# A change to a kernel

A Trainium2 kernel in raw Bass. Each change is traced through the code before it is run; then its result is given, and at the end why.

## The inputs

From the reference program:

~~~python
D_MODEL = 1024
BATCH = 1
SEQ = 256
DEPTH = 4
DEC_BATCH = 8
DEC_SEQ = 1
PAST_LEN = 256
PAGE_SIZE = 128
N_MIXERS = 3
N_RET_LAYERS = (DEPTH + 2) // 3
N_POOL_LAYERS = (DEPTH + 1) // 3
N_ATT_LAYERS = DEPTH // 3
RET_HEADS = 4
RET_DK = D_MODEL // RET_HEADS
RET_DV = 2 * D_MODEL // RET_HEADS
RET_CHUNK = 128
RET_IN = 2 * RET_HEADS * RET_DK + 2 * RET_HEADS * RET_DV
POOL_WINDOWS = (2, 4, 8, 16)
POOL_GROUPS = len(POOL_WINDOWS)
POOL_GW = D_MODEL // POOL_GROUPS
POOL_PREV = max(POOL_WINDOWS) - 1
ATT_GROUPS = ((128, 1), (512, 4), (2048, 16))
ATT_HEADS = 16
ATT_DH = D_MODEL // ATT_HEADS
ATT_IN = len(ATT_GROUPS) * 3 * ATT_HEADS * ATT_DH
FFN_HIDDEN = ((8 * D_MODEL + 3 * 256 - 1) // (3 * 256)) * 256
NORM_EPS = 1e-6
GN_EPS = 1e-5
NEG_INF = -1e30
kernel_name = 'hybrid_retention_pool_dilated_decoder_step'
_drawn_inputs = setup_inputs
def setup_inputs(seed: int = 0) -> dict:
    key = jax.random.key(seed)
    ks = jax.random.split(key, 16)
    d = D_MODEL
    def nrm(k, shape, scale=1.0):
        return jax.random.normal(k, shape, jnp.float32) * scale
    wb = [min(w, PAST_LEN) for (w, _) in ATT_GROUPS]
    return {
        'x_prompt': nrm(ks[0], (BATCH, SEQ, d)),
        'x_sample': nrm(ks[1], (DEC_BATCH, DEC_SEQ, d)),
        'state_ret': nrm(ks[2], (N_RET_LAYERS, DEC_BATCH, RET_HEADS, RET_DK, RET_DV)),
        'state_pool': nrm(ks[3], (N_POOL_LAYERS, DEC_BATCH, POOL_PREV, d)),
        'cache_kv_g0': nrm(ks[4], (N_ATT_LAYERS, DEC_BATCH, wb[0], 2, ATT_HEADS, ATT_DH)),
        'cache_kv_g1': nrm(ks[5], (N_ATT_LAYERS, DEC_BATCH, wb[1], 2, ATT_HEADS, ATT_DH)),
        'cache_kv_g2': nrm(ks[6], (N_ATT_LAYERS, DEC_BATCH, wb[2], 2, ATT_HEADS, ATT_DH)),
        'norm_gains': 1.0 + nrm(ks[7], (DEPTH, 4, d), 0.05),
        'w_in_ret': nrm(ks[8], (N_RET_LAYERS, d, RET_IN), d ** -0.5),
        'w_out_ret': nrm(ks[9], (N_RET_LAYERS, RET_HEADS * RET_DV, d), (RET_HEADS * RET_DV) ** -0.5),
        'w_grp_pool': nrm(ks[10], (N_POOL_LAYERS, POOL_GROUPS, POOL_GW, POOL_GW), POOL_GW ** -0.5),
        'scale_pool': 1.0 + nrm(ks[11], (N_POOL_LAYERS, d), 0.1),
        'w_in_attn': nrm(ks[12], (N_ATT_LAYERS, d, ATT_IN), d ** -0.5),
        'w_out_attn': nrm(ks[13], (N_ATT_LAYERS, d, d), d ** -0.5),
        'w_ffn_in': nrm(ks[14], (DEPTH, d, 2 * FFN_HIDDEN), d ** -0.5),
        'w_ffn_out': nrm(ks[15], (DEPTH, FFN_HIDDEN, d), FFN_HIDDEN ** -0.5),
    }
def setup_inputs(seed=0):
    import zlib
    import numpy as np
    out = dict(_drawn_inputs(seed))
    spreads = {}
    factors = {}
    for name, (base, spread) in spreads.items():
        noise = np.random.default_rng([zlib.crc32(name.encode()), seed]).standard_normal(out[name].shape)
        drawn = base * np.exp(spread * noise) if base else spread * noise
        out[name] = __import__('jax').numpy.asarray(drawn.astype(out[name].dtype))
    for name, factor in factors.items():
        out[name] = (out[name] * factor).astype(out[name].dtype)
    return out
~~~

## The kernel

This version passes the check below. Parts that the changes do not touch are left out, as marked.

~~~python
from contextlib import ExitStack
import numpy as np
import concourse.bass as bass
from concourse import mybir
F32 = mybir.dt.float32
F32R = mybir.dt.float32r
ALU = mybir.AluOpType
ACT = mybir.ActivationFunctionType
AX = mybir.AxisListType
P = 128
D = 1024
SEQ = 256
DECB = 8
T = SEQ + DECB
TH = T // 2
KD = D // P
# ... lines 17 to 22 left out
WINDOWS = (2, 4, 8, 16)
PREV = 15
EPS_RMS, EPS_GN = 1e-6, 1e-5
GAMMA = [1.0 - 2.0 ** (-5 - h) for h in range(RH)]
UC = 256
UMAX = 8 * UC
RAW = 3
SPL = 3
# ... lines 31 to 36 left out
def shape_tables():
# ... lines 38 to 42 left out
    lg = np.log1p(-np.exp2(-5.0 - np.arange(RH)))
    n = np.arange(P)
    ret = np.zeros((P, RET_TAB), np.float32)
    for h in range(RH):
        d = n[None, :] - n[:, None]
        ret[:, h * P:(h + 1) * P] = np.where(d >= 0, np.exp(np.maximum(d, 0) * lg[h]), 0.0) / 16.0
        ret[:, (RH + h) * P:(RH + h + 1) * P] = np.exp((P + d) * lg[h]) / 16.0
        for c in range(2):
# ... lines 51 to 59 stand in the diff
    for back in range(2):
        for g, (w, dil) in enumerate(GROUPS):
            dist = back * P + n[:, None] - n[None, :]
            ok = (dist >= 0) & (dist % dil == 0) & (dist // dil <= w // dil)
            att[:, at:at + P] = np.where(ok, dist * (s[g, 0] / s[0, 0]), 1e32)
# ... lines 65 to 67 left out
    b_new = np.full((P, AH), -1e30)
# ... lines 69 to 81 left out
def trunk(nc, io):
# ... lines 83 to 89 left out
    where = {}
    for sub in range(N_SUB):
# ... lines 92 to 115 left out
        else:
            wi, wo = rows(w_in_attn[0]), rows(w_out_attn[0])
            for quad in range(4):
                for g in range(3):
                    for kind in range(3):
                        c = (g * 3 + kind) * D + quad * UC
# ... lines 122 to 126 left out
    size = [int(np.prod(u.shape[1:])) for u in units]
    on_pool = []
    for sub in range(N_SUB):
        end = where[sub + 1, "in"] if sub + 1 < N_SUB else NU
# ... lines 131 to 137 stand in the diff
    lo_count = [sum(on_pool[v] == on_pool[u] for v in range(u + 1)) for u in range(NU)]
    pair_at = {}
    npair = 0
    for sub in range(N_SUB):
# ... lines 142 to 144 left out
        elif sub // 2 % 3 == 0:
            npair += 24
        elif sub // 2 % 3 == 2:
# ... lines 148 to 151 left out
    POOL_SUB, ATT_SUB = 2, 4
# ... lines 153 to 165 left out
    with ctx:
        def sb(name, shape, dt=F32, stack=ctx):
            return stack.enter_context(nc.sbuf_tensor(name, shape, dt))
        def sem(name):
            return ctx.enter_context(nc.semaphore(name))
        acc = ctx.enter_context(nc.psum_tensor("acc", [P, 4, 512], F32))
        mix = ctx.enter_context(nc.psum_tensor("mix", [P, 4, 512], F32))
        raw = sb("raw", [P, RAW, UMAX])
        w_hi = sb("w_hi", [P, SPL, UMAX], F32R)
        w_lo = sb("w_lo", [P, SPL, UMAX], F32R)
        xT = sb("xT", [P, KD, T])
        y = sb("y", [P, KD, T])
        sq = sb("sq", [P, KD, T])
        g_hi_all = sb("g_hi", [P, KD, T + DECB], F32R)
        g_lo_all = sb("g_lo", [P, KD, T + DECB], F32R)
# ... lines 181 to 183 left out
        gains = sb("gains", [P, KD, 18])
        std = sb("std", [P, T])
        rstd_post = sb("rstd_post", [P, T])
        rstd_pre = sb("rstd_pre", [P, T])
        warm = sb("warm", [P, 1])
        ident, ones = tbase[:, 0:P], tbase[:, P:2 * P]
        eps_rms, eps_gn = tbase[:, 2 * P:2 * P + 1], tbase[:, 2 * P + 1:2 * P + 2]
# ... lines 191 to 197 left out
        with ExitStack() as s:
# ... lines 199 to 212 left out
            q_diag = sb("q_diag", [P, 2, 2, DECB * DECB], F32, s)
            gsq = sb("gsq", [P, 4, T], F32, s)
            grstd = sb("grstd", [P, T], F32, s)
# ... lines 216 to 224 stand in the diff
            pout = sb("pout", [PREV + DECB, D], F32, s)
        with ExitStack() as s:
            tatt = sb("tatt", [P, ATT_TAB], F32, s)
# ... lines 228 to 255 left out
        dP, dst = sq[0:32, 6, 0:UC], sq[0:32, 7, 2 * P:2 * P + 4]
# ... lines 257 to 295 left out
        unit_done, half_done, acc_read = sem("unit_done"), sem("half_done"), sem("acc_read")
        init_turned, init_read = sem("init_turned"), sem("init_read")
        dve_step = sem("dve_step")
        y_squared, y_gained, post_summed = sem("y_squared"), sem("y_gained"), sem("post_summed")
        ao_hi_ready, ao_lo_ready = sem("ao_hi_ready"), sem("ao_lo_ready")
        stat, std_ready, rstd_halved, rstd_spread = (
            sem("stat"), sem("std_ready"), sem("rstd_halved"), sem("rstd_spread"))
        x_new, g_hi_ready, g_lo_ready = sem("x_new"), sem("g_hi_ready"), sem("g_lo_ready")
        x_squared, pre_summed = sem("x_squared"), sem("pre_summed")
# ... lines 305 to 317 left out
        g_silu = sem("g_silu")
        gn_sum, gn_mu, gn_cent, gn_sq, gn_var, gn_std, gn_out = (
            sem("gn_sum"), sem("gn_mu"), sem("gn_cent"), sem("gn_sq"), sem("gn_var"),
# ... lines 321 to 328 stand in the diff
        row_turned, row_evac, kv_stored = sem("row_turned"), sem("row_evac"), sem("kv_stored")
        new_k_in, new_v_in = sem("new_k_in"), sem("new_v_in")
        row_stored = [sem(f"row_stored{i}") for i in range(2)]
# ... lines 332 to 338 left out
            dpv_read = (sem("qb_done"), sem("qb_read"), sem("ds_ready"), sem("ds_turned"), sem("dmax_ready"),
                        sem("dp_exp"), sem("drl_ready"), sem("dp_ready"), sem("dpt_done"), sem("dpt_ready"), sem("dpv_done"),
                        sem("dpv_read"))
# ... lines 342 to 347 stand in the diff
            return acc[:, 2, :] if c else mix[:, 1, :]
        block = ctx.enter_context(nc.Block())
        @block.sync
        def _(sp):
            def cache_piece(quad, kv, g):
                buf, landed = ((kc, kc_in), (vc, vc_in))[kv]
                cols = slice(quad * UC, (quad + 1) * UC)
                if g == 0:
                    src = cache0[0].rearrange("b w t h e -> w b t (h e)")[:, :, kv, cols]
                    sp.dma_start(buf[:, :, 0, :], src).then_inc(landed, 16)
                elif g == 1:
                    src = cache1[0].rearrange("b (w s) t h e -> w b s t (h e)", s=4)[:, :, 0, kv, cols]
                    sp.dma_start(buf[0:64, :, 1, :], src).then_inc(landed, 16)
                else:
                    src = cache2[0].rearrange("b (w s) t h e -> w b s t (h e)", s=16)[:, :, 0, kv, cols]
                    sp.dma_start(buf[64:80, :, 1, :], src).then_inc(landed, 16)
            def att_rows(m):
                quad, g, kind = m // 9, m % 9 // 3, m % 3
                sp.wait_ge(row_evac, 2 * (m // 3) + kind)
                cols = slice(quad * UC, (quad + 1) * UC)
                if kind == 2:
                    out = kv_p[g][0, 0].rearrange("w t h e -> w t (h e)")[:, 1, cols]
                    src = avrow[:, quad % 2, g]
                    if g == 0:
                        src = src[:, 1, :]
                    else:
                        out = out.rearrange("(c p) n -> p c n", p=P)
                    sp.dma_start(out, src).then_inc(row_stored[quad % 2], 16)
                sout = kv_s[g][0, :, 0].rearrange("b t h e -> b t (h e)")[:, kind - 1, cols]
                sp.dma_start(sout, srow[:, g, kind - 1, :]).then_inc(srow_stored[quad % 2], 16)
            sp.dma_start(x_rows[:, :, 0:D // 2], x_half[:, :, 0:D // 2]).then_inc(in_x, 16)
            for u in range(NU):
# ... lines 380 to 400 left out
                if u >= RAW:
                    v = u - RAW
                    sp.wait_ge(lo_by_pool if on_pool[v] else lo_by_dve, lo_count[v])
# ... lines 404 to 406 left out
            for half in range(2):
                cols = slice(512 * half, 512 * half + 512)
                sp.wait_ge(fin_by_act, 2 * half + 2)
                sp.dma_start(y_sample.rearrange("b s d -> (b s) d")[:, cols], srows_out[:, cols]).then_inc(stored, 16)
                sp.wait_ge(fin_by_dve, half + 1)
# ... lines 412 to 415 left out
        def _(act):
            A = nc.scalar.activation
            def hi(u):
                if u >= NU:
                    return
                act.wait_ge(raw_landed[u % RAW], 16 * (u // RAW + 1))
                if u >= SPL:
                    act.wait_ge(unit_done, u - SPL + 1)
# ... lines 424 to 429 stand in the diff
                        A(g_hi[:, k, :], xT[:, k, :], ACT.Copy,
                          scale=gains[:, k, 4 * (sub // 2) + kind:4 * (sub // 2) + kind + 1])\
# ... lines 432 to 447 stand in the diff
                pair = pair_at[sub, "out"] + p
                if p < 3:
                    act.wait_ge(acc_read, pair + 1)
                    A(sq[:, 2 * p:2 * p + 2, :], y[:, 2 * p:2 * p + 2, :], ACT.Square).then_inc(y_squared, 1)
                    act.wait_ge(y_squared, 5 * sub + p + 1)
                    post_gain(sub, p)
                else:
                    for t in range(2):
                        if t == 0:
                            act.wait_ge(half_done, sums_at(sub))
                        else:
                            act.wait_ge(unit_done, out_end(sub))
                        A(sq[:, 6 + t, :], acc[:, 2 * (pair % 2) + t, 0:T], ACT.Square).then_inc(y_squared, 1)
            def root_table():
                A(warm[:], eps_rms, ACT.Sqrt)
# ... lines 463 to 468 stand in the diff
            act.dma_start(few_rows[DECB:DECB + 16, :], gains_d.rearrange("l g d -> (l g) d")).then_inc(in_x, 16)
            act.dma_start(few_rows[DECB + 16:DECB + 17, :], scale_pool).then_inc(in_x, 16)
            act.dma_start(few_rows[0:DECB, :], x_sample.rearrange("b s d -> (b s) d")).then_inc(in_x, 16)
            act.dma_start(x_rows[:, :, D // 2:D], x_half[:, :, D // 2:D]).then_inc(in_rest, 16)
            def first_norm():
                for k in range(KD):
                    act.wait_ge(init_read, k + 1)
                    A(g_hi[:, k, :], xT[:, k, :], ACT.Copy, scale=gains[:, k, 0:1]).then_inc(g_hi_ready, 1)
                    if k == 1:
                        hi(0)
                hi(1)
                for j in range(4):
                    A(sq[:, 2 * j:2 * j + 2, :], xT[:, 2 * j:2 * j + 2, :], ACT.Square).then_inc(x_squared, 1)
                hi(2)
                act.wait_ge(stat, 1)
                A(std[:], mix[:, 0, 0:T], ACT.Sqrt, bias=eps_rms, scale=1.0 / D).then_inc(std_ready, 1)
            def ret_mixer(sub):
                r = ret_subs.index(sub)
                u0 = where[sub, "in"]
                if r:
                    act.wait_ge(unit_done, u0)
# ... lines 490 to 519 left out
                def gn_square(h, late=False):
                    cols = gn_cols(h, late)
                    act.wait_ge(gn_cent, 5 * r + h + late + 1)
                    A(gsq[:, :, cols], oT[:, h % 2, :, cols], ACT.Square).then_inc(gn_sq, 1)
                def gn_sqrt(h, late=False):
                    cols = gn_cols(h, late)
# ... lines 526 to 528 left out
                def ro_split(h, late=False):
                    cols = gn_cols(h, late)
# ... lines 531 to 623 left out
                for p, ahead in enumerate(((5,), (6,), (7,), (8, 9))):
                    if p == 3:
                        root_table()
                    for j in ahead:
                        hi(uo + j)
# ... lines 629 to 633 left out
            def ffn(sub):
                lay = sub // 2
                u0, uo = where[sub, "in"], where[sub, "out"]
                p0 = pair_at[sub, "in"]
                for j in range(KF // 2):
# ... lines 639 to 645 stand in the diff
                        act.wait_ge(prev_summed, 1)
                        for g, w in enumerate(WINDOWS):
                            ins = A(prev_hi[:, 2 * g:2 * g + 2, :], prev_sum[:, 2 * g:2 * g + 2, :], ACT.Copy,
                                    scale=1.0 / w)
                        ins.then_inc(prev_hi_ready, 1)
# ... lines 651 to 657 stand in the diff
                        act.dma_start(pool_p[0, 0], pout[0:PREV, :]).then_inc(pool_stored, 16)
                        act.dma_start(pool_s[0, :, PREV - 1, :], pout[PREV:PREV + DECB, :]).then_inc(pool_stored, 16)
                    if j:
                        hi(u0 + 2 * j + 2)
                    act.wait_ge(acc_read, p0 + 2 * j + 1)
                    A(silu_gate[:, j % 2], gate[:, j % 2], ACT.Silu).then_inc(silu_done, 1)
                    hi(u0 + 2 * j + 3)
                    act.wait_ge(hid_ready, n + 1)
                    A(h_hi[:, 2 * j:2 * j + 2, :], hid[:, j % 2], ACT.Copy).then_inc(h_hi_ready, 1)
                for p in range(4):
                    for j in range(4):
                        if (p, j) == (3, 3):
                            root_table()
                        hi(uo + 4 * p + j + 2)
                    post_square(sub, p)
                if sub == POOL_SUB + 1:
# ... lines 674 to 691 stand in the diff
                act.dma_start(tatt[:], t_att).then_inc(tab_att, 16)
                krows = [0]
                def row_out(n):
# ... lines 695 to 697 left out
                    dst = avrow[:, par, g] if kv else akrow
# ... lines 699 to 707 left out
                    A(srow[:, g, kv, :], mix[0:DECB, 3, 0:UC], ACT.Copy).then_inc(row_evac, 1)
# ... lines 709 to 712 left out
                    cols = slice(quad * UC, (quad + 1) * UC)
                    out = kv_p[g][0, 0].rearrange("w t h e -> w t (h e)")[:, 0, cols]
                    if g == 0:
                        src = dst[:, 1, :]
                    else:
                        out, src = out.rearrange("(c p) n -> p c n", p=P), dst
                    act.dma_start(out, src).then_inc(kv_stored, 16)
# ... lines 720 to 853 left out
            for half in range(2):
                cols = slice(512 * half, 512 * half + 512)
# ... lines 856 to 860 left out
        def _(dve):
            TT, TS, STT = nc.vector.tensor_tensor, nc.vector.tensor_scalar, nc.vector.scalar_tensor_tensor
# ... lines 863 to 867 left out
            def link(ins):
                dve.wait_ge(dve_step, mark(ins))
            def wide(ap, n):
                return ap.unsqueeze(1).broadcast_to([ap.shape[0], n, ap.shape[-1]])
            def lo(u):
                if u >= NU or on_pool[u]:
                    return
                dve.wait_ge(hi_split, u + 1)
                TT(w_lo[:, u % SPL, 0:size[u]], raw[:, u % RAW, 0:size[u]],
                   w_hi[:, u % SPL, 0:size[u]].bitcast(F32), ALU.subtract).then_inc(lo_by_dve, 1)
            def pair_bank(pair):
                return acc[:, 2 * (pair % 2):2 * (pair % 2) + 2, 0:T]
            def g_rest(sub, k):
                if sub == N_SUB:
                    return
                kind = 0 if sub % 2 == 0 else 2
                dve.wait_ge(g_hi_ready, gbase(sub) + k + 1)
                STT(g_lo[:, k, :], xT[:, k, :],
                    gains[:, k, 4 * (sub // 2) + kind:4 * (sub // 2) + kind + 1],
                    g_hi[:, k, :].bitcast(F32), ALU.mult, ALU.subtract).then_inc(g_lo_ready, 1)
            def pre_sum(sub):
                if sub == POOL_SUB:
                    return
# ... lines 891 to 899 stand in the diff
                link(nc.vector.reciprocal(rstd_pre[:], std[:]))
            def post_evac(sub, p, u):
                if p == 3:
                    dve.wait_ge(y_squared, 5 * sub + 3)
                    TT(sq[:, 0:2, :], sq[:, 0:2, :], sq[:, 4:6, :], ALU.add).then_inc(post_summed, 1)
                pair = pair_at[sub, "out"] + p
                if p < 3:
                    dve.wait_ge(unit_done, u + 1)
                if p == 3:
                    for t in range(2):
                        dve.wait_ge(y_squared, 5 * sub + 4 + t)
                        ins = nc.vector.tensor_copy(y[:, 6 + t, :], acc[:, 2 * (pair % 2) + t, 0:T])
                    ins.then_inc(acc_read, 1)
                else:
                    src = mix[:, 2:4, 0:T] if p == 2 and sub in ret_subs else pair_bank(pair)
                    nc.vector.tensor_copy(y[:, 2 * p:2 * p + 2, :], src).then_inc(acc_read, 1)
                if p == 2:
                    dve.wait_ge(y_squared, 5 * sub + 2)
                    link(TT(sq[:, 0:2, :], sq[:, 0:2, :], sq[:, 2:4, :], ALU.add))
            def post_update(sub):
                dve.wait_ge(std_ready, 2 * sub + 2)
                nc.vector.reciprocal(rstd_half, std[:, 0:TH]).then_inc(rstd_halved, 1)
# ... lines 922 to 924 left out
                def scaled(a, b):
                    dve.wait_ge(y_gained, 4 * sub + a // 2 + 1)
# ... lines 927 to 999 left out
                    def evac(s):
                        dst = (rq[:, par], rk[:], rv[:, 0], rv[:, 1], gT[:, par, 0:2, :], gT[:, par, 2:4, :])[s]
                        dve.wait_ge(unit_done, ub + s + 1)
                        TT(dst, pair_bank(pb + s), wide(rstd_pre[:], 2), ALU.mult).then_inc(acc_read, 1)
# ... lines 1004 to 1056 left out
            def prev_part(sub):
# ... lines 1058 to 1060 left out
                for g, w in enumerate(WINDOWS):
                    back = mix[:, 1 + g // 2, (g % 2) * 240:(g % 2) * 240 + 240]\
# ... lines 1063 to 1066 left out
            def prev_rest():
# ... lines 1068 to 1071 left out
                ins.then_inc(prev_lo_ready, 1)
            def ffn(sub):
                lay = sub // 2
                u0, uo, p0 = where[sub, "in"], where[sub, "out"], pair_at[sub, "in"]
                for j in range(KF // 2):
# ... lines 1077 to 1083 left out
                    dve.wait_ge(unit_done, u0 + 2 * j + 1)
                    TT(gate[:, j % 2], pair_bank(p0 + 2 * j), wide(rstd_pre[:], 2), ALU.mult).then_inc(acc_read, 1)
                    lo(u0 + 2 * j + 3)
                    dve.wait_ge(unit_done, u0 + 2 * j + 2)
                    if n:
                        dve.wait_ge(hid_ready, n)
                    TT(up[:], pair_bank(p0 + 2 * j + 1), wide(rstd_pre[:], 2), ALU.mult).then_inc(acc_read, 1)
                    dve.wait_ge(acc_read, p0 + 2 * j + 2)
# ... lines 1092 to 1094 left out
                    TT(hid[:, j % 2], up[:], silu_gate[:, j % 2], ALU.mult).then_inc(hid_ready, 1)
                for p in range(4):
                    for j in range(4):
                        lo(uo + 4 * p + j + 2)
# ... lines 1099 to 1141 stand in the diff
                def pv_evac(j):
                    e = rows_scored(j)
                    quad, t, c = e // 4, e % 4 // 2, e % 2
# ... lines 1145 to 1147 left out
                def biased(j):
# ... lines 1149 to 1163 left out
                    if j % 3 == 2:
                        dve.wait_ge(half_max, 2 * (j // 3) + 2)
                        TT(row_stat("max", e), part_max(j - 1), part_max(j), ALU.min).then_inc(max_ready, 1)
                def inverse(j):
                    e = rows_scored(j)
                    dve.wait_ge(p_exp, e + 1)
                    nc.vector.reciprocal(row_stat("inverse", e), row_stat("sum", e)).then_inc(rl_ready, 1)
# ... lines 1171 to 1291 left out
        def _(pool):
            TT = nc.gpsimd.tensor_tensor
            def lo(u):
                if u >= NU or not on_pool[u]:
                    return
                pool.wait_ge(hi_split, u + 1)
                TT(w_lo[:, u % SPL, 0:size[u]], raw[:, u % RAW, 0:size[u]],
                   w_hi[:, u % SPL, 0:size[u]].bitcast(F32), ALU.subtract).then_inc(lo_by_pool, 1)
            def ret_mixer(sub):
                r = ret_subs.index(sub)
                u0 = where[sub, "in"]
                if r:
                    pool.wait_ge(unit_done, u0)
                nc.gpsimd.memset(v_stack[:].bitcast(F32), 0.0).then_inc(stack_zeroed, 1)
                nc.gpsimd.memset(q_diag[:], 0.0).then_inc(q_zeroed, 1)
                def ro_lo_part(h):
                    cols = gn_cols(h)
                    pool.wait_ge(ro_hi_ready, 5 * r + h + 1)
                    TT(ro_lo[:, 4 * h:4 * h + 4, cols], oT[:, h % 2, :, cols],
                       ro_hi[:, 4 * h:4 * h + 4, cols].bitcast(F32), ALU.subtract).then_inc(ro_lo_ready, 1)
# ... lines 1312 to 1320 left out
            def ffn(sub):
                lay = sub // 2
                u0 = where[sub, "in"]
                for j in range(KF // 2):
                    lo(u0 + 2 * j + 2)
                    if j == 0:
                        lo(u0 + 3)
                    pool.wait_ge(h_hi_ready, (KF // 2) * lay + j + 1)
                    TT(h_lo[:, 2 * j:2 * j + 2, :], hid[:, j % 2], h_hi[:, 2 * j:2 * j + 2, :].bitcast(F32),
                       ALU.subtract).then_inc(h_lo_ready, 1)
# ... lines 1331 to 1338 stand in the diff
            for sub in range(N_SUB):
                if sub % 2:
                    ffn(sub)
                elif sub == POOL_SUB:
                    for p in range(4):
                        lo(where[sub, "out"] + p + 2)
                elif sub == ATT_SUB:
                    pool.wait_ge(lo_by_pool, lo_count[where[sub, "in"] + 1])
                    pool.wait_ge(unit_done, where[sub, "in"])
# ... lines 1348 to 1352 left out
                    def sample_bias(q):
                        pool.wait_ge(ds_summed, q + 1)
                        TT(dS, dS, dbias[:, :, 4 * q:4 * q + 4].unsqueeze(2).broadcast_to([P, 2, DECB, 4]),
                           ALU.add).then_inc(ds_ready, 1)
# ... lines 1357 to 1375 left out
        def _(pe):
            MM, TR = nc.tensor.matmul, nc.tensor.transpose
            def proj(u, pair, x_hi, x_lo, ks, first=True, last=True, ready=None, at=0,
# ... lines 1379 to 1384 left out
                if banks is None:
                    banks = [acc[:, 2 * (pair % 2) + t, 0:T] for t in range(2)]
# ... lines 1387 to 1391 left out
                for t, k in order:
# ... lines 1393 to 1395 left out
                    out, wh = banks[t], w_hi[:, u % SPL, o:o + P]
# ... lines 1397 to 1408 left out
            def proj_two(sub):
                u, pair = where[sub, "in"], pair_at[sub, "in"]
# ... lines 1411 to 1442 left out
            def proj_last(u, pair, x_hi, x_lo, ks, first):
                pe.wait_ge(hi_split, u + 1)
                pe.wait_ge(lo_by_pool if on_pool[u] else lo_by_dve, lo_count[u])
                if first:
                    pe.wait_ge(acc_read, pair - 1)
                for t in range(2):
                    out = acc[:, 2 * (pair % 2) + t, 0:T]
                    for k in range(len(ks)):
                        wh = w_hi[:, u % SPL, k * UC + t * P:k * UC + t * P + P]
# ... lines 1452 to 1456 left out
                    ins.then_inc(unit_done if t else half_done, 1)
            def column_sums(parts, signal, bank=0):
                for j, (src, wait) in enumerate(parts):
                    if wait:
                        pe.wait_ge(*wait)
                    ins = MM(mix[:, bank, 0:T], ones, src, start=(j == 0), stop=(j == len(parts) - 1))
                ins.then_inc(signal, 1)
            def half_sums(parts, signal):
                for j, (src, wait) in enumerate(parts):
                    if wait:
                        pe.wait_ge(*wait)
                    for x in range(2):
# ... lines 1469 to 1474 stand in the diff
                    ins = MM(rstd_wide[:, x * TH:(x + 1) * TH], ident[:, 64 * x:64 * x + 1].broadcast_to([P, P]),
                             rstd_half, start=True, stop=True)
                ins.then_inc(rstd_spread, 1)
            def pre_stat(sub):
                column_sums([(sq[:, 0, :], (pre_summed, sums_at(sub))), (sq[:, 1, :], None),
                             (sq[:, 6, :], (x_squared, 4 * sub + 4)), (sq[:, 7, :], None)], stat)
            def post_stat(sub):
# ... lines 1482 to 1491 stand in the diff
            KK = list(range(KD))
            pe.wait_ge(in_tab, 16)
            for j in range(4):
                MM(mix[:, 3, 0:P], ident, ones, start=True, stop=True)
            pe.wait_ge(in_x, 64)
            for k in range(KD):
# ... lines 1498 to 1501 left out
                cols = slice(k * P, (k + 1) * P)
# ... lines 1503 to 1506 left out
            def proj_first():
                for u in range(2):
                    pe.wait_ge(hi_split, u + 1)
                    for k in range(KD):
                        pe.wait_ge(g_lo_ready, k + 1)
                        for t in range(2):
                            out, wh = acc[:, 2 * u + t, 0:T], w_hi[:, u, k * UC + t * P:k * UC + t * P + P]
# ... lines 1514 to 1516 left out
                for u in range(2):
                    pe.wait_ge(lo_by_pool if on_pool[u] else lo_by_dve, lo_count[u])
# ... lines 1519 to 1523 left out
            def ret_mixer(sub):
                r = ret_subs.index(sub)
                u0 = where[sub, "in"]
# ... lines 1527 to 1668 left out
            def ffn(sub):
                lay = sub // 2
                u0, uo = where[sub, "in"], where[sub, "out"]
                p0, po = pair_at[sub, "in"], pair_at[sub, "out"]
                proj_two(sub)
                for j in range(2, KF):
                    if sub == POOL_SUB - 1 and j == 9:
                        pe.wait_ge(prev_in, 16)
                        n = DECB * PREV
                        for k in range(KD):
                            ins = TR(mix[:, 1 + k // 4, (k % 4) * n:(k % 4 + 1) * n], prev[:, k * P:(k + 1) * P],
                                     ident[0:n, 0:n])
                        ins.then_inc(prev_turned, 1)
                    proj(u0 + j, p0 + j, g_hi, g_lo, KK)
                for p in range(4):
                    for j, (a, b) in enumerate(FO_K):
                        pe.wait_ge(h_lo_ready, (KF // 2) * lay + (b + 1) // 2)
                        if (p, j) == (3, 3):
                            proj_last(uo + 15, po + 3, h_hi, h_lo, list(range(a, b)), first=False)
                        else:
# ... lines 1689 to 1718 stand in the diff
                turned, scored, valued, probs = [0], [0], [0], [0]
                def banks_free():
                    if turned[0]:
# ... lines 1722 to 1724 left out
                def decode_read(q, s):
                    if s == 0:
                        pe.wait_ge(qs_ready, q + 1)
                    elif s <= 4:
# ... lines 1729 to 1735 left out
                def turn_rows(m):
                    quad, g, kind = m // 9, m % 9 // 3, m % 3
                    src = ak[:, quad % 2, g] if kind == 1 else av
                    pe.wait_ge(acc_read, p0 + m + 1)
# ... lines 1740 to 1922 left out
            for sub in range(N_SUB):
                if sub % 2:
                    ffn(sub)
                elif sub == POOL_SUB:
                    pool_mixer(sub)
                elif sub == ATT_SUB:
                    att_mixer(sub)
                else:
                    ret_mixer(sub)
                post_stat(sub)
# ... lines 1933 to 1938 stand in the diff
                    kk = 4 * half + k
                    pe.wait_ge(x_new, x_at(N_SUB, kk))
                    for c in range(3):
                        if c < 2:
                            ins = TR(final_bank(half, c)[:, k * P:(k + 1) * P], xT[:, kk, c * P:(c + 1) * P], ident)
                        else:
                            ins = TR(acc[0:DECB, half, k * P:(k + 1) * P], xT[:, kk, SEQ:T], ident)
# ... lines 1946 to 1968 left out
~~~

## The check

Each version is built for the chip and then run in the instruction-level simulator with its race detector on. The run must end, and the outputs must be finite and agree with the reference within bounds. A version can fail by a data race, a semaphore race, a deadlock, NaN or inf, wrong values, a read of memory that it has not written, or a refusal by the build. The simulator fills memory that was never written with NaN and refuses most reads of bytes that still belong to an earlier tile.

## Change 1, to the kernel above

~~~diff
--- before.py
+++ after.py
@@ -51,9 +51,16 @@
             ret[:, 2 * RH * P + 2 * h + c] = np.exp((2.0 * P - 1.0 - P * c - n) * lg[h])
     for b in range(DECB):
         ret[:, 2 * RH * P + 2 * RH + b] = (n % 32 == b)
-    pool = np.zeros((P, 4 * 16), np.float32)
+    pool = np.zeros((P, 4 * (3 * P + DECB)), np.float32)
+    tok = np.arange(SEQ)
     for g, w in enumerate(WINDOWS):
-        pool[:, 16 * g:16 * g + 16] = w / np.minimum(np.arange(16) + 1.0, w)
+        back = tok[None, :] - tok[:, None]
+        band = np.where((back >= 0) & (back < w), 1.0 / np.minimum(tok + 1.0, w)[None, :], 0.0) - np.eye(SEQ)
+        pool[:, SEQ * g:SEQ * g + SEQ] = band[0:P]
+        pool[:, 4 * SEQ + P * g:4 * SEQ + P * g + P] = band[P:SEQ, P:SEQ]
+        for b in range(DECB):
+            pool[b, 12 * P + DECB * g + b] = 1.0 / w - 1.0
+            pool[DECB + b, 12 * P + DECB * g + b] = 1.0
     s = slopes()
     att = np.zeros((P, ATT_TAB), np.float32)
     at = 0
@@ -131,7 +138,7 @@
         whole = sub % 2 == 0 and sub // 2 % 3 == 0
         after = sub % 2 == 1 and sub // 2 % 3 == 0
         pooled, next_pooled = sub == 2, sub == 3
-        on_pool += [n == 0 if next_pooled and n < 2 else sub > 0 and u % 2 == 1 if n < 2 and not after else
+        on_pool += [True if next_pooled and n < 2 else sub > 0 and u % 2 == 1 if n < 2 and not after else
                     u % 2 == 1 or ((whole or pooled or sub == 4) and n >= 2) or (after and n < 2) or
                     (sub % 2 == 1 and n == 2)
                     for n, u in enumerate(range(where[sub, "in"], end))]
@@ -216,9 +223,10 @@
             st = sb("st", [P, ST, 2, RDV], F32, s)
         with ExitStack() as s:
             sb("ffn_span", [P, 2 * KF * T + 14 * T], F32, s)
-            tpool = sb("tpool", [P, 4, 16], F32, s)
-            pad = sb("pad", [P, 2, 2, 16 + T], F32, s)
-            lev = sb("lev", [P, 2, 2, 16 + SEQ], F32, s)
+            tpool = sb("tpool", [P, 4 * (3 * P + DECB)], F32, s)
+            urow = sb("urow", [P, 4, 2, UC], F32, s)
+            urow_few = sb("urow_few", [2 * DECB, 4, UC], F32, s)
+            pstat = sb("pstat", [P, 8], F32, s)
             prev = sb("prev", [DECB * PREV, D], F32, s)
             prev_sum = sb("prev_sum", [P, KD, DECB], F32, s)
             tail = sb("tail", [P, KD, PREV + DECB], F32, s)
@@ -321,8 +329,10 @@
             sem("gn_std"), sem("gn_out"))
         ro_hi_ready, ro_lo_ready = sem("ro_hi_ready"), sem("ro_lo_ready")
         tab_pool, prev_in, pool_stored = sem("tab_pool"), sem("prev_in"), sem("pool_stored")
-        prev_turned, prev_summed, prev_hi_ready, prev_lo_ready, pad_zeroed = (
-            sem("prev_turned"), sem("prev_summed"), sem("prev_hi_ready"), sem("prev_lo_ready"), sem("pad_zeroed"))
+        prev_turned, prev_summed, prev_hi_ready, prev_lo_ready, stat_ones = (
+            sem("prev_turned"), sem("prev_summed"), sem("prev_hi_ready"), sem("prev_lo_ready"), sem("stat_ones"))
+        row_inverse, band_led, band_late, few_read = (
+            sem("row_inverse"), sem("band_led"), sem("band_late"), sem("few_read"))
         pooled, tail_ready, tail_turned, pout_ready = (
             sem("pooled"), sem("tail_ready"), sem("tail_turned"), sem("pout_ready"))
         tab_att, cache_zeroed, kc_in, vc_in = sem("tab_att"), sem("cache_zeroed"), sem("kc_in"), sem("vc_in")
@@ -342,6 +352,10 @@
         ds_summed, half_max = sem("ds_summed"), sem("half_max")
         fin_turned, fin_by_act, fin_by_dve, stored = (
             sem("fin_turned"), sem("fin_by_act"), sem("fin_by_dve"), sem("stored"))
+        def pooled_bank(g):
+            return (acc[:, 0:2], acc[:, 2:4], mix[:, 2:4], acc[:, 0:2])[g]
+        def few_bank(g):
+            return mix[0:2 * DECB, 2 + g // 2, (g % 2) * UC:(g % 2) * UC + UC]
         def final_bank(half, c):
             if half == 0:
                 return mix[:, 2 + c, :]
@@ -424,6 +438,8 @@
                 A(w_hi[:, u % SPL, 0:size[u]], raw[:, u % RAW, 0:size[u]], ACT.Copy).then_inc(hi_split, 1)
             def pre_norm(sub):
                 kind = 0 if sub % 2 == 0 else 2
+                if sub == POOL_SUB:
+                    hi(where[sub, "in"] + 2)
                 for j in range(4):
                     for k in (2 * j, 2 * j + 1):
                         act.wait_ge(x_new, x_at(sub, k))
@@ -432,16 +448,26 @@
                             .then_inc(g_hi_ready, 1)
                     act.wait_ge(x_new, x_at(sub, 2 * j + 1))
                     A(sq[:, 2 * j:2 * j + 2, :], xT[:, 2 * j:2 * j + 2, :], ACT.Square).then_inc(x_squared, 1)
+                    if sub == POOL_SUB and j == 2:
+                        hi(where[sub, "in"] + 3)
+                        act.wait_ge(unit_done, where[sub, "in"] + 1)
+                        A(urow[:, 0].rearrange("p c n -> p (c n)"), acc[:, 0, :], ACT.Copy).then_inc(acc_read, 1)
+                if sub == POOL_SUB:
+                    act.wait_ge(stat_ones, 1)
+                    act.wait_ge(stat, 2 * sub + 1)
+                    A(pstat[:, 0:2], mix[:, 1, 0:2], ACT.Sqrt, bias=eps_rms, scale=1.0 / D)
+                    A(pstat[0:DECB, 2:3], mix[0:DECB, 1, 2:3], ACT.Sqrt, bias=eps_rms[0:DECB], scale=1.0 / D)
+                    n = PREV + DECB
+                    A(pstat[0:n, 3:4], mix[0:n, 1, 3:4], ACT.Sqrt, bias=eps_rms[0:n], scale=1.0 / D)\
+                        .then_inc(std_ready, 1)
+                    return
                 hi(where[sub, "in"] + 2)
-                if sub == POOL_SUB:
-                    hi(where[sub, "in"] + 3)
-                    hi(where[sub, "in"] + 4)
                 act.wait_ge(stat, 2 * sub + 1)
-                A(std[:], mix[:, sub == POOL_SUB, 0:T], ACT.Sqrt, bias=eps_rms, scale=1.0 / D).then_inc(std_ready, 1)
+                A(std[:], mix[:, 0, 0:T], ACT.Sqrt, bias=eps_rms, scale=1.0 / D).then_inc(std_ready, 1)
             def post_gain(sub, p):
                 kind = 1 if sub % 2 == 0 else 3
                 for k in (2 * p, 2 * p + 1):
-                    column = 17 if sub == POOL_SUB else 4 * (sub // 2) + kind
+                    column = 4 * (sub // 2) + kind
                     ins = A(y[:, k, :], y[:, k, :], ACT.Copy, scale=gains[:, k, column:column + 1])
                 ins.then_inc(y_gained, 1)
             def post_square(sub, p):
@@ -463,6 +489,8 @@
             def post_std(sub):
                 act.wait_ge(stat, 2 * sub + 2)
                 A(std[:, 0:TH], mix[:, 0, 0:TH], ACT.Sqrt, bias=eps_rms, scale=1.0 / D).then_inc(std_ready, 1)
+                if sub == POOL_SUB:
+                    return
                 act.wait_ge(acc_read, pair_at[sub, "out"] + 4)
                 post_gain(sub, 3)
             act.dma_start(tbase[:], t_base).then_inc(in_tab, 16)
@@ -639,7 +667,7 @@
                     n = (KF // 2) * lay + j
                     if sub == POOL_SUB - 1 and j == 1:
                         act.dma_start(prev[:], state_pool[0].rearrange("b s d -> (b s) d")).then_inc(prev_in, 16)
-                        act.dma_start(tpool[:], t_pool.rearrange("p (g t) -> p g t", g=4)).then_inc(tab_pool, 16)
+                        act.dma_start(tpool[:], t_pool).then_inc(tab_pool, 16)
                         act.dma_start(pool_s[0, :, 0:PREV - 1, :], state_pool[0, :, 1:PREV, :])\
                             .then_inc(pool_stored, 16)
                     if sub == POOL_SUB - 1 and j == 7:
@@ -651,7 +679,8 @@
                     if sub == POOL_SUB + 1 and j == 1:
                         act.wait_ge(tail_turned, 1)
                         for half in range(2):
-                            A(pout[:, 512 * half:512 * half + 512], mix[0:PREV + DECB, 2 + half, :], ACT.Copy)\
+                            A(pout[:, 512 * half:512 * half + 512], mix[0:PREV + DECB, 2 + half, :], ACT.Copy,
+                              scale=pstat[0:PREV + DECB, 7:8])\
                                 .then_inc(pout_ready, 1)
                     if sub == POOL_SUB + 1 and j == 2:
                         act.wait_ge(pout_ready, 2)
@@ -674,18 +703,21 @@
                     act.wait_ge(pool_stored, 48)
                 post_std(sub)
             def pool_mixer(sub):
+                act.wait_ge(tab_pool, 16)
+                act.wait_ge(row_inverse, 1)
+                A(tpool[:, 4 * SEQ:12 * P], tpool[:, 4 * SEQ:12 * P], ACT.Copy, scale=pstat[:, 5:6])
+                few = tpool[0:2 * DECB, 12 * P:12 * P + 4 * DECB]
+                A(few, few, ACT.Copy, scale=pstat[0:2 * DECB, 6:7]).then_inc(band_late, 1)
+                hi(where[sub, "in"] + 4)
                 for g in range(4):
-                    act.wait_ge(pooled, g + 1)
-                    for k in (2 * g, 2 * g + 1):
-                        ins = A(sq[:, k, :], y[:, k, :], ACT.Square, scale=gains[:, k, 16:17])
-                        if k % 2 or g == 3:
+                    for t in range(2):
+                        k = 2 * g + t
+                        act.wait_ge(pooled, k + 1)
+                        ins = A(sq[:, k, :], pooled_bank(g)[:, t, 0:T], ACT.Square, scale=gains[:, k, 16:17])
+                        if t or g == 3:
                             ins.then_inc(y_squared, 1)
-                    if g < 3:
-                        act.wait_ge(y_squared, 5 * sub + g + 1)
-                        post_gain(sub, g)
-                    if g == 2:
-                        hi(where[sub, "in"] + 5)
                 post_std(sub)
+                hi(where[sub, "in"] + 5)
             def att_mixer(sub):
                 u0, p0, uo = where[sub, "in"], pair_at[sub, "in"], where[sub, "out"]
                 act.wait_ge(cache_zeroed, 1)
@@ -891,9 +923,10 @@
                 dve.wait_ge(x_squared, 4 * sub + 2)
                 link(TT(sq[:, 0:2, :], sq[:, 0:2, :], sq[:, 2:4, :], ALU.add))
             def pre_rest(sub):
-                if sub != POOL_SUB:
-                    dve.wait_ge(x_squared, 4 * sub + 3)
-                    TT(sq[:, 0:2, :], sq[:, 0:2, :], sq[:, 4:6, :], ALU.add).then_inc(pre_summed, 1)
+                if sub == POOL_SUB:
+                    return
+                dve.wait_ge(x_squared, 4 * sub + 3)
+                TT(sq[:, 0:2, :], sq[:, 0:2, :], sq[:, 4:6, :], ALU.add).then_inc(pre_summed, 1)
                 if sub == 0:
                     lo(1)
                 dve.wait_ge(std_ready, 2 * sub + 1)
@@ -1099,43 +1132,42 @@
                     post_evac(sub, p, uo + 4 * p + 3)
             def pool_mixer(sub):
                 u0, p0 = where[sub, "in"], pair_at[sub, "out"]
-                def evac(g):
-                    w = WINDOWS[g]
-                    banks = acc[:, 2 * ((p0 + g) % 2):2 * ((p0 + g) % 2) + 2, :]
+                def lead(g):
                     dve.wait_ge(unit_done, u0 + g + 1)
-                    if g >= 2:
-                        dve.wait_ge(pooled, g - 1)
-                        dve.wait_ge(acc_read, p0 + g - 1)
-                    link(TT(pad[:, g % 2, :, 16:], banks[:, :, 0:T], wide(rstd_pre[:], 2), ALU.mult))
-                    STT(y[:, 2 * g:2 * g + 2, SEQ:T], pad[:, g % 2, :, 16 + SEQ:], 1.0 / w - 1.0,
-                        banks[:, :, T:T + DECB], ALU.mult, ALU.add).then_inc(acc_read, 1)
-                def window(g):
-                    w = WINDOWS[g]
-                    src = pad[:, g % 2]
-                    if g:
-                        dve.wait_ge(pooled, g)
-                    for level in range(g + 1):
-                        sh, dst = 2 ** level, lev[:, level % 2]
-                        link(TT(dst[:, :, 16:], src[:, :, 16:16 + SEQ], src[:, :, 16 - sh:16 + SEQ - sh], ALU.add))
-                        src = dst
-                    link(TT(src[:, :, 16:32], src[:, :, 16:32], wide(tpool[:, g, :], 2), ALU.mult))
-                    STT(y[:, 2 * g:2 * g + 2, 0:SEQ], src[:, :, 16:], 1.0 / w, pad[:, g % 2, :, 16:16 + SEQ],
-                        ALU.mult, ALU.subtract).then_inc(pooled, 1)
-                dve.wait_ge(pad_zeroed, 1)
+                    if g == 1:
+                        dve.wait_ge(acc_read, p0 + 1)
+                    nc.vector.tensor_copy(urow[:, g].rearrange("p c n -> p (c n)"), acc[:, g, :]).then_inc(acc_read, 1)
+                def few(half):
+                    dve.wait_ge(unit_done, u0 + 2 * half + 2)
+                    nc.vector.tensor_copy(urow_few[:, 2 * half:2 * half + 2, :].rearrange("p g n -> p (g n)"),
+                                          mix[0:2 * DECB, 2 + half, :]).then_inc(few_read, 1)
+                def band(half):
+                    cols = tpool[:, 2 * SEQ * half:2 * SEQ * half + 2 * SEQ]
+                    TS(cols, cols, pstat[:, 4:5], None, ALU.mult).then_inc(band_led, 1)
+                dve.wait_ge(stat_ones, 1)
                 dve.wait_ge(tab_pool, 16)
-                evac(0)
-                evac(1)
-                window(0)
-                evac(2)
-                window(1)
-                evac(3)
-                window(2)
-                window(3)
-                link(TT(tail[:], xT[:, :, SEQ - PREV:T], wide(rstd_pre[:, SEQ - PREV:T], KD), ALU.mult))
-                TT(tail[:], tail[:], gains[:, :, 4 * (sub // 2):4 * (sub // 2) + 1]
+                lead(1)
+                few(0)
+                TT(tail[:], xT[:, :, SEQ - PREV:T], gains[:, :, 4 * (sub // 2):4 * (sub // 2) + 1]
                    .broadcast_to([P, KD, PREV + DECB]), ALU.mult).then_inc(tail_ready, 1)
-                for j in (3, 4, 5):
-                    lo(u0 + j)
+                dve.wait_ge(std_ready, 2 * sub + 1)
+                nc.vector.reciprocal(pstat[:, 4:8], pstat[:, 0:4]).then_inc(row_inverse, 1)
+                dve.wait_ge(row_inverse, 1)
+                band(0)
+                lead(2)
+                lead(3)
+                few(1)
+                band(1)
+                for g in range(4):
+                    for t in range(2):
+                        k = 2 * g + t
+                        dve.wait_ge(pooled, k + 1)
+                        if t:
+                            dve.wait_ge(y_squared, 5 * sub + (1, 2, 3, 5)[g])
+                        elif g == 3:
+                            dve.wait_ge(y_squared, 5 * sub + 4)
+                        ins = TS(y[:, k, :], pooled_bank(g)[:, t, 0:T], gains[:, k, 17:18], None, ALU.mult)
+                    ins.then_inc(y_gained, 1)
             def att_mixer(sub):
                 u0, p0, uo = where[sub, "in"], pair_at[sub, "in"], where[sub, "out"]
                 s_first = slopes()[0]
@@ -1331,8 +1363,7 @@
                     if j:
                         lo(u0 + 2 * j + 3)
                     if sub == POOL_SUB - 1 and j == 2:
-                        nc.gpsimd.memset(pad[:], 0.0)
-                        nc.gpsimd.memset(lev[:], 0.0).then_inc(pad_zeroed, 1)
+                        nc.gpsimd.memset(pstat[:], 1.0).then_inc(stat_ones, 1)
                 for j in range(16):
                     lo(where[sub, "out"] + j + 2)
             lo(1)
@@ -1469,6 +1500,11 @@
                         ins = MM(mix[64 * x:64 * x + 64, 0, 0:TH], ones[:, 0:64], src[:, x * TH:(x + 1) * TH],
                                  start=(j == 0), stop=(j == len(parts) - 1), tile_position=(0, 64 * x))
                 ins.then_inc(signal, 1)
+            def turn_tail():
+                pe.wait_ge(tail_ready, 1)
+                for k in range(KD):
+                    ins = TR(mix[0:PREV + DECB, 2 + k // 4, (k % 4) * P:(k % 4 + 1) * P], tail[:, k, :], ident)
+                ins.then_inc(tail_turned, 1)
             def spread_rstd(sub):
                 pe.wait_ge(rstd_halved, sub + 1)
                 for x in range(2):
@@ -1482,10 +1518,6 @@
                 if sub == POOL_SUB:
                     half_sums([(sq[:, k, :], (y_squared, 5 * sub + (1, 1, 2, 2, 3, 3, 4, 5)[k])) for k in range(KD)],
                               stat)
-                    pe.wait_ge(tail_ready, 1)
-                    for k in range(KD):
-                        ins = TR(mix[0:PREV + DECB, 2 + k // 4, (k % 4) * P:(k % 4 + 1) * P], tail[:, k, :], ident)
-                    ins.then_inc(tail_turned, 1)
                     return
                 half_sums([(sq[:, 0, :], (post_summed, sums_at(sub))), (sq[:, 1, :], None),
                            (sq[:, 6, :], (y_squared, 5 * sub + 4)), (sq[:, 7, :], (y_squared, 5 * sub + 5))], stat)
@@ -1689,30 +1721,68 @@
                             proj(uo + 4 * p + j, po + p, h_hi, h_lo, list(range(a, b)), first=(j == 0), last=(j == 3))
             def pool_mixer(sub):
                 u0, p0 = where[sub, "in"], pair_at[sub, "out"]
+                def tokens(x, k, c):
+                    return x[:, k, c * P:(c + 1) * P] if c < 2 else x[:, k, SEQ:T + DECB]
                 def group(g):
-                    u, pair, width = u0 + g, p0 + g, T + DECB
+                    u = u0 + g
+                    out = (acc[:, g, 0:UC], acc[:, g, UC:2 * UC], few_bank(g))
                     pe.wait_ge(hi_split, u + 1)
-                    pe.wait_ge(acc_read, pair - 1)
+                    pe.wait_ge(acc_read, p0)
                     for k in range(2):
+                        wh = w_hi[:, u % SPL, k * UC:(k + 1) * UC]
                         pe.wait_ge(g_lo_ready, gbase(sub) + 2 * g + k + 1)
-                        for t in range(2):
-                            out = acc[:, 2 * (pair % 2) + t, 0:width]
-                            wh = w_hi[:, u % SPL, k * UC + t * P:k * UC + t * P + P]
-                            MM(out, wh, g_hi_all[:, 2 * g + k, :], start=(k == 0), stop=False)
-                            MM(out, wh, g_lo_all[:, 2 * g + k, :], start=False, stop=False)
+                        for c in range(3):
+                            MM(out[c], tokens(g_hi_all, 2 * g + k, c), wh, start=(k == 0 and c != 1), stop=False)
+                            MM(out[c], tokens(g_lo_all, 2 * g + k, c), wh, start=False, stop=False)
                     pe.wait_ge(lo_by_pool if on_pool[u] else lo_by_dve, lo_count[u])
                     for k in range(2):
-                        for t in range(2):
-                            ins = MM(acc[:, 2 * (pair % 2) + t, 0:width],
-                                     w_lo[:, u % SPL, k * UC + t * P:k * UC + t * P + P], g_hi_all[:, 2 * g + k, :],
-                                     start=False, stop=(k == 1))
+                        wl = w_lo[:, u % SPL, k * UC:(k + 1) * UC]
+                        for c in range(3):
+                            ins = MM(out[c], tokens(g_hi_all, 2 * g + k, c), wl, start=False, stop=(k == 1 and c > 0))
                     ins.then_inc(unit_done, 1)
+                def row_sums(j):
+                    pe.wait_ge(x_squared, 4 * sub + j + 1)
+                    for k in (2 * j, 2 * j + 1):
+                        for c, a, b in ((0, 0, P), (2, SEQ, T), (3, SEQ - PREV, T), (1, P, SEQ)):
+                            ins = MM(mix[0:b - a, 1, c:c + 1], sq[:, k, a:b], ones[:, 0:1],
+                                     start=(k == 0 and c == 0), stop=(k == KD - 1 and c == 1))
+                    if j == 3:
+                        ins.then_inc(stat, 1)
+                def windows(g):
+                    if g == 0:
+                        pe.wait_ge(acc_read, p0 + 2)
+                        pe.wait_ge(few_read, 1)
+                        pe.wait_ge(band_late, 1)
+                    elif g == 1:
+                        pe.wait_ge(acc_read, p0 + 4)
+                    elif g == 2:
+                        pe.wait_ge(few_read, 2)
+                    else:
+                        pe.wait_ge(y_squared, 5 * sub + 1)
+                        pe.wait_ge(y_gained, 4 * sub + 1)
+                    pe.wait_ge(band_led, g // 2 + 1)
+                    for t in range(2):
+                        feat = slice(t * P, (t + 1) * P)
+                        out = pooled_bank(g)[:, t]
+                        MM(out[:, 0:P], urow[:, g, 0, feat], tpool[:, SEQ * g:SEQ * g + P], start=True, stop=True)
+                        MM(out[:, P:SEQ], urow[:, g, 0, feat], tpool[:, SEQ * g + P:SEQ * g + SEQ],
+                           start=True, stop=False)
+                        MM(out[:, P:SEQ], urow[:, g, 1, feat], tpool[:, 4 * SEQ + P * g:4 * SEQ + P * g + P],
+                           start=False, stop=True)
+                        MM(out[:, SEQ:T], urow_few[:, g, feat],
+                           tpool[0:2 * DECB, 12 * P + DECB * g:12 * P + DECB * g + DECB], start=True, stop=True)\
+                            .then_inc(pooled, 1)
                 pe.wait_ge(prev_lo_ready, 1)
                 group(0)
                 group(1)
-                column_sums([(sq[:, k, :], (x_squared, 4 * sub + k // 2 + 1)) for k in range(KD)], stat, bank=1)
+                row_sums(0)
+                row_sums(1)
                 group(2)
+                row_sums(2)
+                row_sums(3)
                 group(3)
+                for g in range(4):
+                    windows(g)
             def att_mixer(sub):
                 u0, p0 = where[sub, "in"], pair_at[sub, "in"]
                 uo, po = where[sub, "out"], pair_at[sub, "out"]
@@ -1933,6 +2003,8 @@
                 for j in range(15):
                     if j == 6:
                         spread_rstd(sub)
+                        if sub == POOL_SUB:
+                            turn_tail()
                     MM(mix[:, 1, 0:P], ident, ones, start=True, stop=True)
             for half in range(2):
                 for k in range(4):
~~~

### Trace

1. Hunks in order.
- Pool table: `[P, 64]` becomes `[P, 4*(3*P+DECB)]`, banded matrices.
- `on_pool`: both first units of sub 3 go to Pool.
- SBUF: `pad`, `lev` out; `urow`, `urow_few`, `pstat` in; `tpool` larger.
- Semaphores: `pad_zeroed` out; `stat_ones`, `row_inverse`, `band_led`, `band_late`, `few_read` in.
- Helpers: `pooled_bank` (acc 0:2, acc 2:4, mix 2:4, acc 0:2) and `few_bank` (mix 2, 3).
- ACT: `pre_norm`, `post_gain`, `post_std`, `pout` scale, `pool_mixer`.
- DVE: `pre_rest`, `pool_mixer`.
- Pool: memset of `pstat`.
- PE: `turn_tail`, `post_stat`, `pool_mixer`, warm loop.

2. Table values. `back = tok[None, :] - tok[:, None]` puts source tokens on rows and destinations on columns. The product of `urow[:, g, 0, feat]` and a band gives [feature, destination], average minus self. Band rows are scaled by the source token's 1/std: `pstat` 4 for tokens 0–127, 5 for 128–255. Few rows 0–7 carry `1/w - 1` and scale by column 6. Rows 8–15 carry 1.0, and column 6 there stays 1 because the memset left column 2 at 1.0. This equals the removed STT. Numerically sound.

3. Space. The pool stack is 61248 (`ffn_span`, KF = 22) + 6272 + 8192 + 4096 + 32 + 4096 + 256 + 736 + 4096 = 89024 bytes. The printed common tensors are 73728 (raw, w_hi, w_lo) + 25344 (xT, y, sq) + 17408 (g) + 576 + 3168 + 32 = 120256. A `tbase` of 258 columns adds about 1056. The sum is 210336 against the about 208 KiB usable per the Trainium skill's SBUF page. It fits by about 2.6 KiB if lines 181–183 add only `tbase` and views; those lines are left out.

4. Weight units. DVE no longer runs `lo(u0+3..u0+5)`. Pool's loop `lo(where[sub, "out"] + p + 2)` handles u0+2..u0+5 if "out" equals u0 here, as the old code needed for its own Pool units. u0+4 and u0+5 are now on Pool, and `lo_count` is recomputed from the same list. ACT's `hi` order stays u0+2, +3, +4, +5, then sub 3's +6. Closed.

5. Can ACT stall for ever in `pre_norm` at j == 2? `hi(u0+3)` and the `urow` copy wait `unit_done` u0+1, which is group(0). Group(0) needs `g_lo_ready` for k = 0, 1, `prev_lo_ready` and the splits of u0. ACT issued g_hi 0..5 before the wait, so DVE can finish g_rest 0 and 1. Group(2) needs g_hi 4, 5, also issued. No cycle.

6. `acc_read`: ACT makes p0+1, lead(1) waits for that and makes p0+2, then lead(2) and lead(3) make p0+3 and p0+4. DVE cannot overtake ACT, so values are unambiguous. windows(0) waits p0+2 before writing acc 0:2; windows(1) waits p0+4 before acc 2:4. windows(2) waits `few_read` 2 before mix 2:4. windows(3) waits ACT's squares and DVE's gains of group 0. Write-after-read orders close.

7. Written bits in `group`. c = 0, k = 0 starts and clears the whole bank; c = 1 shares that bank, does not start, finds clear bits and overwrites. Few banks start per g; g = 1's start clears g = 0's bits only after g = 0 ended, and data stays. In `row_sums` only k = 0, c = 0 starts, with 128 output partitions, so all quadrants clear; columns 2, 3, 1 then overwrite first and accumulate after. Closed.

8. `few_bank` and mix 2, 3 while DVE may still be using `rstd_wide` for sub 1: does that bank overlap? Its definition is left out. In the earlier code the tail was turned into all of mix 2 and 3 before `spread_rstd(2)`, and ACT read it in sub 3, so `rstd_wide` cannot lie there. Closed by inference.

9. `turn_tail` now follows `spread_rstd`, which waits `rstd_halved`. DVE issues that after all its reads of mix 2:4, and `post_stat` waited for ACT's squares. `pout` reads `pstat` column 7 after ACT's `row_inverse` wait. Closed.

10. New placement of `prev` (bytes 79840–83936 of the stack) overlies whatever ret buffer ends there, perhaps `st`. The waits on its stores are left out, so this remains unresolved.

11. PSUM reads in the last phase. ACT runs `act.wait_ge(pooled, k + 1)` then a Square of `pooled_bank(g)[:, t, 0:T]`. DVE runs `dve.wait_ge(pooled, k + 1)` then `TS(y[:, k, :], pooled_bank(g)[:, t, 0:T], ...)`. Is there an order between the two reads of the same bank? At t = 1, `if t: dve.wait_ge(y_squared, ...)` places DVE after ACT. At g = 3, t = 0, the `elif` waits 4.

12. At g = 0, 1, 2 with t = 0 neither branch runs. ACT's increment `if t or g == 3` also gives no count there. For k = 4: PE raises `pooled` to 5; ACT reads mix bank 2, columns 0:264, all partitions; DVE reads the same bank on the same condition. The previous DVE wait, y_squared 5*sub+2, covers ACT's squares up to k = 3 only. Nothing else lies between them.

13. Can the queues separate them by chance? For k = 0 DVE is still at lead(3), few(1) and band(1) after group(3), so ACT probably reads first. By k = 4, PE's window matmuls may set the pace, and both engines can be released by the same `pooled` count. No wait enforces the lag.

14. The Trainium skill's PSUM page counts ScalarE-read with VectorE-read on one bank × quadrant as a `PSUM_COLLISION`, with wrong data in the readers. The existing `post_evac` at p == 3 serialises just such a pair: DVE waits `y_squared` for each t before copying the acc bank that ACT squared. The new t = 1 waits serve no other purpose, since ACT no longer touches `y`.

15. Weighing. Values, counters, written bits and progress all close. The fault is the unordered ACT and DVE reads of one bank for g < 3, t = 0, certain as a missing order and likely as an overlap at k = 4. Less certain are the tight space and the `prev` overlay. The forecast is a PSUM bank conflict, with doubt whether two reads are reported.

Verdict before the run: it fails with a data race (chance of passing: 42 in 100).

### Result

The version failed with a data race.

~~~text
PsumBankConflict: PSUM bank conflict (core 0): Activation READ(acc) and the earlier DVE READ(acc) both use PSUM bank 0, partitions 0-31, and nothing orders them: the earlier instruction is DVE instruction #287 and engine Activation is only synchronized with DVE instructions through #282.
Prior Instruction I-3767 : DVE TensorScalarPtr wait:S[pooled]>=1 out=[dt.float32@y_set:[[2112, 128], [1, 264]]] in=[dt.float32@acc_set:[[2048, 128], [1, 264]], dt.float32@gains_set+17:[[144, 128], [1, 1]]] op0=AluOpType.mult reverse0=False op1=AluOpType.bypass reverse1=False apply_transpose=False is_tensor_scalar_addr=False is_scalar_tensor_tensor=False is_tensor_tensor_scan=False negate_second_output=False 
Current Instruction I-1432 : ACT Activation wait:S[pooled]>=1 out=[dt.float32@sq_set:[[2112, 128], [1, 264]]] in=[dt.float32@acc_set:[[2048, 128], [1, 264]], 0, dt.float32@gains_set+16:[[144, 128], [1, 1]], 0] func=ActivationFunctionType.Square 
~~~

## Trying a fix

Steps 11 and 12 found this fault. The message shows it at g = 0, t = 0: DVE #287 and Activation both read acc bank 0 after `pooled` >= 1, with Activation synchronized through DVE #282 only. The t = 0 reads of g = 1 and 2 share it.

~~~diff
--- before.py
+++ after.py
@@ -1163,5 +1163,5 @@
                         k = 2 * g + t
                         dve.wait_ge(pooled, k + 1)
-                        if t:
+                        if t or g < 3:
                             dve.wait_ge(y_squared, 5 * sub + (1, 2, 3, 5)[g])
                         elif g == 3:
~~~

For g < 3 both DVE reads now wait until ACT has squared both banks. At g = 3 the waits for 4 and 5 already order them. No count changes, and ACT waits only on PE's `pooled` there. `windows(3)` needs only group 0's square and gain, so no cycle arises. The remaining risk is a later fault that this one hid, in `turn_tail`, the overlays of left-out buffers or the values. Chance of passing: 78 in 100.

The patched version passed the check.

The run confirms that the pair is now ordered and that no further fault stops the check; the patched version was not run on a chip. It cures the fault, giving up the overlap of DVE's t = 0 gain with ACT's t = 1 square in groups 0 to 2. The forecast's "needs only group 0's square and gain" is false: `windows(3)` also waits on `band_led` 2, without a cycle.

## Why change 1 failed

The deciding rule is in the Trainium skill's PSUM page: two engines must not access one bank and quadrant at once, reads against reads included. Before the change DVE alone read the pool mixer's products, from `acc`, and ACT squared `y` in SBUF.

A chip would be harmed where the two overlap: that page measured the pairing raising `PSUM_COLLISION` on every execute, with mostly wrong data. Whether these two overlap on a chip is not run.

The trace in hindsight. Steps 11 and 12 decided it, and step 14 supplied the rule.

Step 13's "For k = 0 ... so ACT probably reads first" did not hold in the simulator: the message calls the DVE read the earlier one, and that is the pair reported. Step 15's "likely as an overlap at k = 4" is neither borne out nor refuted.

Step 15's doubt whether two reads are reported is settled: they are. The tight space of step 3 and the `prev` overlay of step 10 remain in the patched version, which the check accepted. Steps 3, 4, 8 and 10 rested on left-out lines; step 5 passed over the `raw_landed` wait, whose feeding lines are also left out.

To carry over. When ScalarE and VectorE both read one bank and quadrant of PSUM, check for every trip of the loop, the even-numbered ones included, that waits order the two reads, directly or through another engine, because two reads of one bank and quadrant at once collide.
